# A change to a kernel

A Trainium2 kernel in raw Bass. Each change is traced through the code before it is run; then its result is given, and at the end why.

## The inputs

From the reference program:

~~~python
D_MODEL = 1024
BATCH = 1
SEQ = 512
DEPTH = 1
CHUNK = 64
ATT_HEADS = 8
ATT_KV_HEADS = 2
HEAD_DIM = 64
WINDOW = 128
WIN_CHUNKS = WINDOW // CHUNK
ATT_WIDTH = ATT_HEADS * HEAD_DIM
KV_WIDTH = ATT_KV_HEADS * HEAD_DIM
SSD_INNER = D_MODEL
SSD_HEAD_DIM = 64
SSD_HEADS = SSD_INNER // SSD_HEAD_DIM
SSD_GROUPS = 2
SSD_STATE = 64
CONV_WIDTH = 4
SSD_CONV_DIM = SSD_INNER + 2 * SSD_GROUPS * SSD_STATE
DT_MIN = 0.001
DT_MAX = 0.1
N_EXPERT_GROUPS = 4
EXPERTS_PER_GROUP = 8
N_EXPERTS = N_EXPERT_GROUPS * EXPERTS_PER_GROUP
TOP_K_INNER = 2
D_FF_EXPERT = 256
PLE_DIM = 256
LN_EPS = 1e-5
RMS_EPS = 1e-5
DN_ALPHA = (2 * DEPTH) ** 0.25
DN_BETA = (8 * DEPTH) ** -0.25
NEG_INF = -1e30
IN_PROJ_DIM = ATT_WIDTH + 2 * KV_WIDTH + SSD_INNER + SSD_CONV_DIM + SSD_HEADS + 2 * D_MODEL
kernel_name = 'hybrid_swa_ssd_hmoe_deepnorm'
~~~

The reference program's inputs, by name, type and shape:

~~~text
x: float32 [1, 512, 1024]
p: float32 [1, 1, 512, 256]
ln0_w: float32 [1024]
ln0_b: float32 [1024]
w_in: float32 [1, 1024, 5136]
b_gate: float32 [1, 2, 1024]
conv_w: float32 [1, 4, 1280]
conv_b: float32 [1, 1280]
dt_bias: float32 [1, 16]
a_log: float32 [1, 16]
d_skip: float32 [1, 16]
ssd_norm_w: float32 [1, 1024]
sinks: float32 [1, 8]
w_out_attn: float32 [1, 512, 1024]
w_out_ssd: float32 [1, 1024, 1024]
w_out: float32 [1, 1024, 1024]
ln1_w: float32 [1, 1024]
ln1_b: float32 [1, 1024]
w_router_group: float32 [1, 1024, 4]
b_router_group: float32 [1, 4]
w_router_expert: float32 [1, 1024, 32]
b_router_expert: float32 [1, 32]
w_exp_gate: float32 [1, 4, 8, 1024, 256]
w_exp_up: float32 [1, 4, 8, 1024, 256]
w_exp_down: float32 [1, 4, 8, 256, 1024]
w_ple: float32 [1, 256, 1024]
w_ple_gate: float32 [1, 1024, 1024]
b_ple_gate: float32 [1, 1024]
ln2_w: float32 [1, 1024]
ln2_b: float32 [1, 1024]
~~~

## The kernel

This version passes the check below. Parts that the changes do not touch are left out, as marked.

~~~python
from contextlib import ExitStack
import concourse.bass as bass
from concourse import mybir
ALU = mybir.AluOpType
ACT = mybir.ActivationFunctionType
F32 = mybir.dt.float32
F32R = mybir.dt.float32r
I32 = mybir.dt.int32
U32 = mybir.dt.uint32
AX = mybir.AxisListType
P = 128
D = 1024
S = 512
NT = S // P
KD = D // P
# ... lines 16 to 22 left out
PLE = 256
# ... lines 24 to 27 left out
SLOTS, SLOT = 12, 2048
CAP = 64
EXTRA = 2 * S // CAP - 1
# ... lines 31 to 36 left out
def stream_order(aps):
    w_in = aps["w_in"][0].rearrange("(k p) n -> p k n", p=P)
    def cols(c):
        return [(w_in[:, :, c:c + 256], slice(0, P), "kn", slice(0, 256))]
    out = [cols(COL_XBC + 256 * s) for s in range(5)]
    out += [cols(COL_KV)]
    for s in range(2):
        out.append([(w_in[:, :, 256 * g + 64 * (2 * s + j):][:, :, 0:64], slice(0, P), "kn",
                     slice(128 * j + 64 * g, 128 * j + 64 * g + 64)) for j in range(2) for g in range(2)])
# ... lines 46 to 51 left out
    for s in range(2):
        out.append([(woa[g, s], slice(64 * g, 64 * g + 64), "kN", slice(0, D)) for g in range(2)])
    def rows(w, s):
        return [(w[256 * s:256 * s + 256, :].rearrange("(k p) n -> p k n", p=P), slice(0, P), "kN",
                 slice(0, D))]
    out += [rows(aps["w_out_ssd"][0], s) for s in range(4)]
    out += [rows(aps["w_out"][0], s) for s in range(4)]
    assert len(out) == len(SLOT_OF)
    return out
SEQ_XBC, SEQ_KV, SEQ_Q, SEQ_Z, SEQ_WOA, SEQ_WOS, SEQ_WO = (0, 5, 6, 8, 20, 22, 26)
SEQ_GATE = (12, 14, 16, 18)
PROJ = 20
HI_OF = [(4, 5, 8, 9, 10, 11)[seq % 6] if seq < 12 else 4 + seq % 2 for seq in range(PROJ)]
H_SLOT = 6
SLOT_OF = [seq % 4 for seq in range(PROJ)] + [0, 1, 2, 3, 4, 5, 0, 1, 8, 9]
GATE_SLOT = 8
DVE_RESTS = (10, 14)
def uses():
    out = [("pe_xbc", 2 * s + 2) for s in range(5)] + [("pe_kv", 2)] + [("pe_q", 2), ("pe_q", 4)]
# ... lines 71 to 77 stand in the diff
EARLY = 4
AHEAD = 5
NO_TOKEN = 4 * ROWS
FAR = 4 * ROWS
LATE = {p: (((5 + p, 0),), ((5 + p, 1),), ()) for p in range(7)}
# ... lines 83 to 87 left out
def psum_plan(sems):
# ... lines 89 to 137 left out
    for c in range(NT):
# ... lines 139 to 151 left out
        unit(("yT", c), 2, ("yT_read", c + 1))
    for n in range(KD):
        unit(("ya", n), 1, ("ya_read", n + 1))
    for n in range(KD):
        unit(("ys", n), 1, ("ys_read", n + 1))
    for i in range(NT):
        for b in range(2):
            unit(("mix", i, b), 1, ("mix_read", 2 * i + b + 1))
# ... lines 160 to 189 left out
def block_kernel(nc, aps, out):
    with ExitStack() as ctx:
        def sem(name):
            return ctx.enter_context(nc.semaphore(name))
        with nc.sbuf_tensor("ring_r", [P, RING], F32R) as ring_r:
            with nc.sbuf_tensor("t_r", [P, 4096], F32R) as t_r:
                pass
            with nc.sbuf_tensor("arena_r", [P, ARENA], F32R) as arena_r:
                pass
        ring_words = ctx.enter_context(nc.sbuf_tensor("ring", [P, RING], F32))
        arena = ctx.enter_context(nc.sbuf_tensor("arena", [P, ARENA], F32))
        place = [0]
        def region(n):
            a = place[0]
            place[0] += n
            return a
        def at(base, n, parts=(0, P)):
            if base < RING:
                return ring_words[parts[0]:parts[0] + parts[1], base:base + n]
            return arena[parts[0]:parts[0] + parts[1], base - RING:base - RING + n]
        def shaped(base, pattern, rounded=False, **k):
            n = 1
            for v in k.values():
                n *= v
            if rounded:
                words = ring_r[:, base:base + n] if base < RING else arena_r[:, base - RING:base - RING + n]
            else:
                words = at(base, n)
            return words.rearrange(pattern, **k)
        R_RING = region(SLOTS * SLOT)
        R_T = region(4096)
        R_DT = region(2 * KD * 16)
        R_H, R_Z = region(4096), region(4096)
        R_X = region(5120)
        R_Y = region(2048)
        R_A = region(7168)
        ring = shaped(R_RING, "p (s k n) -> p s k n", s=SLOTS, k=KD, n=256)
        ringN = shaped(R_RING, "p (s k n) -> p s k n", s=SLOTS, k=2, n=D)
        h = shaped(R_H, "p (i n) -> p i n", i=NT, n=D)
        hT = shaped(R_T, "p (k t) -> p k t", k=KD, t=S)
        hT_hi = shaped(R_RING + H_SLOT * SLOT, "p (k t) -> p k t", True, k=KD, t=S)
        hT_lo = shaped(R_T, "p (k t) -> p k t", True, k=KD, t=S)
        ring_parts = shaped(R_RING, "p (s k n) -> p s k n", True, s=SLOTS, k=KD, n=256)
        sz = shaped(R_Z, "p (i n) -> p i n", i=NT, n=D)
        yT = shaped(R_Z, "p (i k t) -> p i k t", i=NT, k=KD, t=P)
        yT_hi = shaped(R_A, "p (i k t) -> p i k t", True, i=NT, k=KD, t=P)
        yT_lo = shaped(R_Z, "p (i k t) -> p i k t", True, i=NT, k=KD, t=P)
        wos_hi = [shaped(R_RING + s * SLOT, "p (k n) -> p k n", True, k=2, n=D) for s in (6, 7)]
        wos_hi += [t_r[:, s * SLOT:(s + 1) * SLOT].rearrange("p (k n) -> p k n", k=2) for s in (0, 1)]
# ... lines 239 to 244 stand in the diff
        vt = shaped(R_A + 2560, "p (i n) -> p i n", i=NT, n=P)
        vT = at(R_A + 6144, S)
        dtT = at(R_A + 6656, S, (0, 16))
        bias = shaped(R_A + 3072, "p (m w) -> p m w", m=8, w=256)
        prob = shaped(R_A + 5120, "p (m w) -> p m w", m=4, w=256)
        probT = shaped(R_A + 6144, "p (m w t) -> p m w t", m=4, w=2, t=P)
        ln_rows = at(R_A + 5120, 2 * D, (0, 1))
        ctanh = shaped(R_Z, "p (b t) -> p b t", b=2, t=S)
        xtok = at(R_A, D)
        xdt = at(R_A + 1024, D)
        xdec = at(R_A + 2048, D)
        y = at(R_A + 3072, D)
        lmat = shaped(R_A + 4096, "p (b m t) -> p b m t", b=2, m=4, t=P)
        state = at(R_A + 5120, 512)
        btok = at(R_A + 5632, P)
        cbm = shaped(R_A + 5760, "p (g t) -> p g t", g=2, t=P)
        tmp = at(R_A + 6016, D)
        A1w, A1b = at(R_A, D), at(R_A + 1024, D)
        bple = at(R_A + 2048, D)
        gact = shaped(R_RING + GATE_SLOT * SLOT, "p (n g t) -> p n g t", n=KD, g=2, t=S)
        gtmp = shaped(R_A + 5120, "p (b t) -> p b t", b=2, t=S)
        p_in = shaped(R_A + 6144, "p (i n) -> p i n", i=NT, n=PLE)
        pT = shaped(R_X + 4096, "p (k t) -> p k t", k=2, t=S)
        pgw = [shaped(r, "p (k n) -> p k n", k=KD, n=PS) for r in (R_A + 3072, R_Y, R_Z, R_Z + SLOT)]
        wple = shaped(R_X + 2048, "p (k n) -> p k n", k=2, n=D)
        pgt = shaped(R_A + 6144, "p (b t) -> p b t", b=4, t=PS)
        h1_words = shaped(R_Z, "p (i n) -> p i n", i=NT, n=D)
# ... lines 272 to 276 left out
        eact_wide = shaped(R_X + 1024, "p (b k n) -> p b n k", b=2, k=2, n=P)
        eact = shaped(R_X + 1024, "p (b n) -> p b n", b=2, n=FF)
        eth = shaped(R_X + 1024 + 2 * FF, "p (b n) -> p b n", b=2, n=FF)
        xg = shaped(R_A, "p (k n) -> p k n", k=KD, n=P)
        xgT = [shaped(r, "p (k t) -> p k t", k=KD, t=P) for r in (R_X, R_A + D)]
        first_hot = [shaped(R_A + D + 512 * c, "p (i r) -> p i r", i=NT, r=P) for c in range(2)]
        eactT = shaped(R_A + 5632, "p (b k t) -> p b k t", b=2, k=2, t=P)
        eout = shaped(R_A + 3072, "p (b n) -> p b n", b=2, n=D)
        last_rows, last_rowsT = (shaped(R_X + 4096 + 512 * j, "p (i r) -> p i r", i=NT, r=P) for j in range(2))
# ... lines 286 to 288 left out
        par_rows = at(R_A, P, (0, 74))
# ... lines 290 to 307 left out
        rw = [shaped(R_A + 5120 + NT * NE * j, "p (i n) -> p i n", i=NT, n=NE) for j in range(6)]
        upto = shaped(R_A + 5120 + NT * NE * 4, "p (i n) -> p i n", i=NT, n=NE)
        rv = [at(region(NT), NT) for _ in range(12)]
        iota_e = at(region(NE), NE)
        cnt = [at(R_A + 5888 + NE * j, NE) for j in range(6)]
        ctlf = at(region(EXTRA + 2), EXTRA + 2)
        second_half = shaped(R_A + 5120, "p (i r) -> p i r", i=NT, r=P)
# ... lines 315 to 321 left out
        info = ctx.enter_context(nc.sbuf_tensor("info", [P, ROWS // P, 2], I32))
        token_info = ctx.enter_context(nc.sbuf_tensor("token_info", [P, NT, 2, 2], I32))
        w_row = info[:, :, 0].bitcast(F32)
        row_info = info[:, :, :].rearrange("p q a -> p (q a)").bitcast(U32)
        storeU = ctx.enter_context(nc.sbuf_tensor("storeU", [P, PAIRS], U32))
        rowsU = ctx.enter_context(nc.sbuf_tensor("rowsU", [P, 2 * NT], U32))
        first_row = at(R_DT + P, NE)
        above = at(R_DT + P + NE, S // CAP - 1)
# ... lines 330 to 333 left out
        first_token = ctx.enter_context(nc.sbuf_tensor("first_token", [P, 2], U32))
        ctl = ctx.enter_context(nc.sbuf_tensor("ctl", [P, EXTRA + 2], I32))
# ... lines 336 to 338 left out
        h1_dram = nc.dram_tensor("h1_rows", [S, D], F32).ap()
        slot_in = [sem(f"slot_in{s}") for s in range(SLOTS)]
        s_aT_mm = sem("aT_mm")
        s_aT_sb = sem("aT_sb")
        s_acs_exp = sem("acs_exp")
        s_act_stats = sem("act_stats")
        s_act_sums = sem("act_sums")
        s_ah_ready = sem("ah_ready")
# ... lines 347 to 353 stand in the diff
        s_conv_read = sem("conv_read")
        s_ctl_ready = sem("ctl_ready")
        s_ctanh_done = sem("ctanh_done")
        s_dist_in = sem("dist_in")
# ... lines 358 to 369 left out
        s_h1_ready = sem("h1_ready")
        s_first_read = sem("first_read")
        s_h1_st = sem("h1_st")
# ... lines 373 to 388 left out
        s_ln_in = sem("ln_in")
        s_m_ready = sem("m_ready")
        s_mix_read = sem("mix_read")
        s_mix_ready = sem("mix_ready")
        s_nmax_ready = sem("nmax_ready")
# ... lines 394 to 400 stand in the diff
        s_pe_cb = sem("pe_cb")
        s_pe_dt = sem("pe_dt")
        s_pe_g = sem("pe_g")
        s_pe_h1T = sem("pe_h1T")
# ... lines 405 to 408 left out
        s_pe_mix = sem("pe_mix")
# ... lines 410 to 422 left out
        s_pe_ya = sem("pe_ya")
        s_pe_yd = sem("pe_yd")
        s_pe_yo = sem("pe_yo")
        s_pe_ys = sem("pe_ys")
# ... lines 427 to 443 left out
        s_small_in = sem("small_in")
# ... lines 445 to 447 left out
        s_w_hi = sem("w_hi")
        s_w_lo = sem("w_lo")
        s_wdt_split = sem("wdt_split")
        s_hT_hi = sem("hT_hi")
        s_wsmall_in = sem("wsmall_in")
        s_xT_mm = sem("xT_mm")
        s_xdec_ready = sem("xdec_ready")
        s_xdt_ready = sem("xdt_ready")
# ... lines 456 to 463 stand in the diff
        s_y_ready = sem("y_ready")
        s_ya_read = sem("ya_read")
        s_yd_read = sem("yd_read")
        s_yo_read = sem("yo_read")
        s_ys_read = sem("ys_read")
        s_z_read = sem("z_read")
        s_zeroed = sem("zeroed")
        sems = {x.name: x for x in (
# ... lines 472 to 474 left out
            s_yd_read, s_yo_read, s_ys_read, s_z_read, s_pe_g, s_pe_kv, s_pe_mix,
            s_pe_q, s_pe_xbc, s_pe_ya, s_pe_ys, s_pe_z)}
        x_in = [sem(f"x_in{i}") for i in range(NT)]
        y_gath = [sem(f"y_gath{i}") for i in range(NT)]
        pgw_in = [sem(f"pgw_in{b}") for b in range(2)]
# ... lines 480 to 482 left out
        def bank(key, n=512, banks=1):
            b = plan[key][0]
            flat = psum[:, b:b + banks, :].rearrange("p b n -> p (b n)")
            return flat[:, 0:n]
# ... lines 487 to 491 left out
        p_v = aps["p"][0, 0].rearrange("(i p) n -> p i n", p=P)
        out_v = out[0].rearrange("(i p) n -> i p n", p=P)
        def landings(slot, seq):
            return sum(len(loads[q]) for q in range(seq + 1) if SLOT_OF[q] == slot)
        def arrived(eng, seq):
            eng.wait_ge(slot_in[SLOT_OF[seq]], 16 * landings(SLOT_OF[seq], seq))
        def w_parts(seq):
            return ring_parts[:, HI_OF[seq]], ring_parts[:, SLOT_OF[seq]]
# ... lines 500 to 509 left out
        def _(sp):
            for j, name in enumerate(("ln0_w", "ln0_b")):
                sp.dma_start(ln_rows[:, D * j:D * (j + 1)], aps[name].rearrange("(a n) -> a n", a=1)).then_inc(s_ln0_in, 16)
            for i in range(NT):
                sp.dma_start(h[:, i, :], x_v[:, i, :]).then_inc(x_in[i], 16)
            for seq, parts in enumerate(loads):
                slot = SLOT_OF[seq]
                if seq >= 4:
                    name, value = FREED[seq - 4]
                    sp.wait_ge(sems[name], value)
                for src, rows, kind, columns in parts:
                    view = (ring if kind == "kn" else ringN)[rows, slot, :, columns]
                    sp.dma_start(view, src).then_inc(slot_in[slot], 16)
                if seq == 3:
                    sp.dma_start(w_dt, aps["w_in"][0].rearrange("(k p) n -> p k n", p=P)[:, :, COL_DT:COL_DT + 16])\
                        .then_inc(s_wsmall_in, 16)
                    sp.dma_start(w_rt[:, :, 0:NG], aps["w_router_group"][0].rearrange("(p k) n -> p k n", p=P))\
                        .then_inc(s_wsmall_in, 16)
                    sp.dma_start(w_rt[:, :, NG:36], aps["w_router_expert"][0].rearrange("(p k) n -> p k n", p=P))\
                        .then_inc(s_wsmall_in, 16)
            w_pg = aps["w_ple_gate"][0].rearrange("(p k) n -> p k n", p=P)
            def gate_slice(s):
                sp.dma_start(pgw[s], w_pg[:, :, PS * s:PS * (s + 1)]).then_inc(pgw_in[s % 2], 16)
            def weights_in(p, places):
                for half in range(2):
                    for w, t in ((0, wg), (1, wu), (2, wd)):
                        if 3 * half + w not in places:
                            continue
                        slot = expert_slot(p % 2, half, w)
                        if p < 2:
                            name, value = MOE_FREED[slot]
# ... lines 541 to 567 stand in the diff
                sp.wait_ge(s_y_mm, p - 1)
                weights_in(p, (2, 5))
            sp.wait_ge(s_ctl_ready, 1)
            pairs = sp.value_load(ctl[0:1, EXTRA + 1:EXTRA + 2], min_val=0, max_val=MORE_PAIRS)
            with sp.Fori(0, MORE_PAIRS) as j:
                with sp.If(pairs > j):
                    sp.wait_ge(s_y_mm, j + LAST)
                    sp.wait_ge(s_pe_pl, 4 * NT)
                    sp.dma_start(h1_again, h1_dram.rearrange("(i p) (k n) -> p i k n", p=P, k=KD)).then_inc(s_h1_st, 16)
                    for half in range(2):
                        e = sp.value_load(ctl[0:1, bass.ds(j * 2 + half, 1)], min_val=0, max_val=NE - 1)
                        for w, t in ((0, wg), (1, wu)):
                            src = t[bass.ds(e, 1)].rearrange("a (p k) f -> p (a k) f", p=P)
                            slot = expert_slot(0, half, w)
                            sp.dma_start(ring[:, slot], src).then_inc(slot_in[slot], 16)
                        src = wd[bass.ds(e, 1)].rearrange("a (p k) n -> p (a k) n", p=P)
                        slot = expert_slot(0, half, 2)
                        sp.dma_start(ringN[:, slot], src).then_inc(slot_in[slot], 16)
                sp.nop()
        @block.gpsimd
        def _(pool):
            steps = [0]
            def link(ins):
                steps[0] += 1
                ins.then_inc(s_pool_step, 1)
                pool.wait_ge(s_pool_step, steps[0])
# ... lines 594 to 609 left out
            zt = shaped(R_Y, "p (r n) -> p r n", r=2, n=D)
# ... lines 611 to 618 left out
            def rest(seq):
                hi, lo = w_parts(seq)
                pool.wait_ge(s_w_hi, seq + 1)
                g.tensor_tensor(lo, ring[:, SLOT_OF[seq]], hi.bitcast(F32), ALU.subtract).then_inc(s_w_lo, 1)
# ... lines 623 to 628 left out
            for dst, name in ((dt_bias, "dt_bias"), (a_row, "a_log"), (dskip, "d_skip"), (sink, "sinks"),
                              (rbias[:, 0:NG], "b_router_group"), (rbias[:, NG:36], "b_router_expert")):
                pool.dma_start(dst, aps[name].broadcast_to([P, dst.shape[1]])).then_inc(s_small_in, 16)
# ... lines 632 to 638 left out
            pool.wait_ge(s_w_lo, DVE_RESTS[1])
            for seq in range(DVE_RESTS[1], PROJ):
# ... lines 641 to 649 left out
                       allow_small_or_imprecise_dtypes=True).then_inc(s_consts, 1)
            g.iota(first_row, pattern=[[CAP, NE]], base=0, channel_multiplier=0,
                   allow_small_or_imprecise_dtypes=True).then_inc(s_consts, 1)
            g.iota(above, pattern=[[CAP, S // CAP - 1]], base=CAP, channel_multiplier=0,
                   allow_small_or_imprecise_dtypes=True).then_inc(s_consts, 1)
# ... lines 655 to 664 stand in the diff
                g.indirect_dma_start(
                    out=xg.rearrange("p k n -> p (k n)"), out_offset=None, in_=h1_dram,
                    in_offset=bass.IndirectOffsetOnAxis(ap=tokens, axis=0),
                    bounds_check=S - 1, oob_is_err=False).then_inc(s_xg_in, 16)
            pool.wait_ge(s_h1_st, 16 * NT)
# ... lines 670 to 687 left out
            for p in range(LAST):
                if p == LAST - 1:
                    pool.wait_ge(s_pe_pl, 4 * NT)
                    for dst, name in ((w_ln2, "ln2_w"), (b_ln2, "ln2_b")):
                        pool.dma_start(dst, aps[name].broadcast_to([P, D])).then_inc(s_ln_in, 16)
# ... lines 693 to 710 left out
            pool.wait_ge(s_ln_in, 64)
            last_normed(base[:, NT - 1, :], w_ln2, b_ln2, 1)
        @block.tensor
        def _(pe):
            mm, tr = nc.tensor.matmul, nc.tensor.transpose
            def opened(key, n=512, banks=1):
                for s, v in plan[key][1]:
                    pe.wait_ge(s, v)
                return bank(key, n, banks)
# ... lines 720 to 725 left out
            for j, key in enumerate(("ln0_w", "ln0_b")):
                o = opened(key, D, 2)
                for b in range(2):
                    t = mm(o[:, 512 * b:512 * b + 512], ones[0:1, :], ln_rows[:, D * j + 512 * b:D * j + 512 * b + 512],
# ... lines 730 to 732 left out
            tr(opened("par")[:, 0:74], par_rows, ident[0:74, 0:74]).then_inc(s_pe_par, 1)
            def h_turned(i):
                pe.wait_ge(s_h_ready, i + 1)
                for b in range(2):
                    o = opened(("hT", i, b))
# ... lines 738 to 741 left out
            def thrice(o, w_hi, w_lo, h_hi, h_lo, first, last, h_stationary=False):
                for j, (a, b) in enumerate(((w_hi, h_hi), (w_hi, h_lo), (w_lo, h_hi)) if not h_stationary else
                                           ((h_hi, w_hi), (h_hi, w_lo), (h_lo, w_hi))):
                    t = mm(o, a, b, start=(first and j == 0), stop=(last and j == 2))
                return t
            def proj(o, seq, columns, signal):
                pe.wait_ge(s_w_lo, seq + 1)
                w_hi, w_lo = w_parts(seq)
                for k in range(KD):
                    t = thrice(o, w_hi[:, k, columns], w_lo[:, k, columns], hT_hi[:, k, :], hT_lo[:, k, :],
                               k == 0, k == KD - 1)
                t.then_inc(signal, 1)
            def proj_tokens(o, seq, columns, i):
                pe.wait_ge(s_w_lo, seq + 1)
                w_hi, w_lo = w_parts(seq)
                ts = slice(i * P, (i + 1) * P)
                for k in range(KD):
                    t = thrice(o, w_hi[:, k, columns], w_lo[:, k, columns], hT_hi[:, k, ts], hT_lo[:, k, ts],
                               k == 0, k == KD - 1, h_stationary=True)
                return t
            def tile_of(n):
                return slice((n % 2) * P, (n % 2 + 1) * P)
            def proj_half(o, seq, columns, half):
                pe.wait_ge(s_hT_read, 4 * half + 4)
                pe.wait_ge(s_w_lo, seq + 1)
                w_hi, w_lo = w_parts(seq)
                ts = slice(2 * P * half, 2 * P * (half + 1))
# ... lines 769 to 829 left out
            def attend(n):
# ... lines 831 to 835 left out
                o = opened(("av", n), 256)
                for m in range(4):
                    g = (m // 2) * HD
                    for w in range(kt):
                        t = mm(o[g:g + HD, (m % 2) * P:(m % 2 + 1) * P], vt[:, i - kt + 1 + w, g:g + HD],
# ... lines 841 to 843 left out
            def gate():
                g = next(gate_units)
                n, b = gate_of(g)
                proj(opened(("g", g)), SEQ_GATE[n // 2] + b, tile_of(n), s_pe_g)
# ... lines 848 to 858 left out
            def chunk_in(c):
                ts = slice(c * P, (c + 1) * P)
                o = opened(("xt", c), D, 2)
                for k in range(KD):
                    t = tr(o[:, k * P:(k + 1) * P], xs[:, k, ts], ident)
                t.then_inc(s_pe_xt, 1)
                o = opened(("cb", c), D, 2)
                tr(o[:, 0:P], xs[:, 8, ts], ident)
                for g in range(2):
                    gs = slice(64 * g, 64 * g + 64)
                    mm(o[:, P + g * 512:2 * P + g * 512], xs[gs, 8, ts], xs[gs, 9, ts], start=True, stop=True)
                mm(o[:, 256:272], upper, dta[:, c, :], start=True, stop=True)
                mm(o[:, 272:288], ones, dta[:, c, :], start=True, stop=True).then_inc(s_pe_cb, 1)
            chunk_in(0)
            for c in range(NT):
                ts = slice(c * P, (c + 1) * P)
                def seg(q):
                    o = opened(("seg", c, q))
                    for m in range(4):
                        hh = 4 * q + m
                        t = mm(o[:, m * P:(m + 1) * P], dta[:, c, hh:hh + 1].broadcast_to([P, P]), upper,
# ... lines 880 to 884 left out
                if c:
                    o = opened(("yo", c), D, 2)
                    pe.wait_ge(s_st_read, c)
                    for g in range(2):
                        gs = slice(64 * g, 64 * g + 64)
                        t = mm(o[:, g * 512:(g + 1) * 512], xs[gs, 9, ts], state[gs, :], start=True, stop=True)
                    t.then_inc(s_pe_yo, 1)
                o = opened(("yd", c), D, 2)
                pe.wait_ge(s_xdt_ready, c + 1)
                for q in range(4):
                    pe.wait_ge(s_m_ready, 4 * c + q + 1)
                    for m in range(4):
                        hh = 4 * q + m
                        t = mm(o[:, hh * SP:(hh + 1) * SP], lmat[:, q % 2, m, :], xdt[:, hh * SP:(hh + 1) * SP],
# ... lines 899 to 902 left out
                if c < NT - 1:
                    o = opened(("st", c))
                    pe.wait_ge(s_xdec_ready, c + 1)
                    pe.wait_ge(s_cb_act, c + 1)
                    for g in range(2):
                        gs = slice(64 * g, 64 * g + 64)
                        t = mm(o[gs, :], btok[:, gs], xdec[:, g * 512:(g + 1) * 512], start=True, stop=True)
# ... lines 910 to 915 left out
                o = opened(("yT", c), D, 2)
# ... lines 917 to 920 left out
            for s in range(2):
                arrived(pe, SEQ_WOA + s)
            for n in range(KD):
                o = opened(("ya", n))
                for j in range(4):
# ... lines 926 to 932 stand in the diff
                    s, c = k // 2, slice(n * P, (n + 1) * P)
                    pe.wait_ge(s_w_lo, PROJ + s + 1)
# ... lines 935 to 952 stand in the diff
                    t = tr(o[:, i * P:(i + 1) * P], p_in[:, i, kk * P:(kk + 1) * P], ident)
                t.then_inc(s_pe_pT, 1)
            def route(o, i):
                pe.wait_ge(s_wsmall_in, 16 * 3)
                pe.wait_ge(s_h1T_read, i + 1)
                for k in range(KD):
                    t = mm(o[:, 36 * i:36 * i + 36], h1T[:, i, k, :], w_rt[:, k, :], start=(k == 0),
                           stop=(k == KD - 1))
                return t
            for i in range(NT):
                pe.wait_ge(s_h1_ready, i + 1)
                o = opened(("h1T", i), D, 2)
# ... lines 965 to 967 left out
                if i == 1:
                    logits = opened("rt", NT * 36)
# ... lines 970 to 976 left out
            def ple_half(n, half):
                s, i = divmod(n, NT)
                if half == 0:
                    pe.wait_ge(pgw_in[s % 2], 16 * (s // 2 + 1))
# ... lines 981 to 984 left out
                for k in range(4 * half, 4 * half + 4):
                    mm(ple_bank(n)[:, 0:PS], h1T[:, i, k, :], pgw[s][:, k, :], start=(k == 0), stop=(k == KD - 1))
                if half:
                    for k in range(2):
                        t = mm(ple_bank(n)[:, PS:2 * PS], pT[:, k, i * P:(i + 1) * P], wple[:, k, PS * s:PS * (s + 1)],
                               start=(k == 0), stop=(k == 1))
                    t.then_inc(s_pe_pl, 1)
            def rows_turned_in(p):
                pe.wait_ge(s_xg_in, 16 * p + 16)
                for b in range(2):
                    if p == 0:
                        o = opened(("xf", b))
# ... lines 997 to 1004 left out
            for n in range(EARLY):
                opened(("pl", n))
                ple_half(n, 0)
                ple_half(n, 1)
                if n == RANKS_AFTER:
                    pe.wait_ge(s_sel_ready, 1)
                    o = opened("rk", 160)
                    flat = lambda t, a, b: t[:, a:b, :].rearrange("p i n -> p (i n)")
                    mm(o[:, 0:128], upstrict, flat(rw[0], 0, NT), start=True, stop=False)
                    mm(o[:, 32:128], ones, flat(upto, 0, NT - 1), start=False, stop=True)
                    t = mm(o[:, 128:160], ones, flat(upto, NT - 1, NT), start=True, stop=True)
                    t.then_inc(s_pe_rk, 1)
                if n > RANKS_AFTER:
                    pe.wait_ge(s_onehot_ready, 2 * (n - 1))
                    o = opened(("first", n - 2), 2)
                    for i in range(NT):
                        for c in range(2):
                            t = mm(o, first_hot[c][:, i, :], tokw[:, i, c, :], start=(i == c == 0), stop=(i == NT - 1 and c == 1))
# ... lines 1023 to 1026 left out
            sides = [slice(half * CAP, (half + 1) * CAP) for half in range(2)]
            def gathered(o, k):
                for i in range(NT):
                    t = mm(o, h1_again[:, i, k, :], more_hot[:, i, :], start=(i == 0), stop=(i == NT - 1))
                return t
            def gate_up(former, parity, copied):
# ... lines 1033 to 1036 left out
                for k in range(KD):
                    for half in range(2):
                        s = expert_slot(parity, half, 0)
                        t = mm(psum[sides[half], parity, :], xgT[parity][:, k, sides[half]], ring[:, s:s + 2, k, :],
# ... lines 1041 to 1099 left out
            with pe.Fori(0, MORE_PAIRS) as j:
                with pe.If(pairs > j):
                    pe.wait_ge(s_onehot_ready, j + 5)
                    pe.wait_ge(s_h1_st, j * 16 + 16 * NT + 16)
# ... lines 1104 to 1130 left out
            pe.wait_ge(s_ln_in, 64)
# ... lines 1132 to 1136 left out
        def _(act):
            A = nc.scalar.activation
            def copy(dst, src):
                return nc.scalar.copy(dst, src)
# ... lines 1141 to 1163 left out
            copy(par[:, 66:74], bank("par")[:, 66:74]).then_inc(s_par_read, 1)
            def part(seq):
# ... lines 1166 to 1169 left out
                copy(w_parts(seq)[0], ring[:, SLOT_OF[seq]]).then_inc(s_w_hi, 1)
            for i in range(NT):
                if i < 3:
                    part(i)
                for b in range(2):
                    act.wait_ge(s_pe_hT, 2 * i + b + 1)
                    copy(hT_hi[:, 4 * b:4 * b + 4, i * P:(i + 1) * P],
                         bank(("hT", i, b)).rearrange("p (k t) -> p k t", k=4)).then_inc(s_hT_hi, 1)
            act.wait_ge(s_wsmall_in, 16 * 3)
            copy(w_dt_hi, w_dt).then_inc(s_wdt_split, 1)
# ... lines 1180 to 1187 left out
            copy(dtT, bank("dtT")[0:16]).then_inc(s_dtT_read, 1)
            part(8)
            act.wait_ge(s_pe_kv, 1)
            copy(kT, bank("k")).then_inc(s_kv_read, 1)
            act.wait_ge(s_pe_kv, 2)
            copy(vT, bank("vT")).then_inc(s_kv_read, 1)
            part(9)
            act.wait_ge(s_par_read, 1)
            for j in range(4):
                act.wait_ge(s_pe_q, j + 1)
                copy(qT[:, j, :], bank(("q", j))).then_inc(s_q_read, 1)
# ... lines 1199 to 1204 left out
            copy(vt, bank("v").rearrange("p (i n) -> p i n", i=NT)).then_inc(s_kv_read, 1)
# ... lines 1206 to 1219 left out
            def probs_out(n):
# ... lines 1221 to 1224 left out
                copy(probT[:, :, 0:w, :], bank(("pt", n), D, 2).rearrange("p (m w t) -> p m w t", m=4, w=2)[:, :, 0:w, :])\
                    .then_inc(s_pt_read, 1)
            def attn_out(n):
# ... lines 1228 to 1231 left out
                copy(yaT[:, 2 * hf:2 * hf + 2, i * P:(i + 1) * P], bank(("av", n), 256).rearrange("p (j t) -> p j t", j=2))\
# ... lines 1233 to 1242 left out
            def gate_tanh(g):
# ... lines 1244 to 1249 left out
                if g % 2 and 14 + g // 2 < PROJ:
                    part(14 + g // 2)
            for c in range(NT):
# ... lines 1253 to 1255 left out
                copy(xtok, bank(("xt", c), D, 2)).then_inc(s_xt_read, 1)
# ... lines 1257 to 1260 left out
                copy(btok, o[:, 0:P])
# ... lines 1262 to 1270 left out
            act.wait_ge(s_pe_g, 2 * KD)
            for s in range(4):
                arrived(act, SEQ_WOS + s)
                copy(wos_hi[s], ringN[:, SLOT_OF[SEQ_WOS + s]]).then_inc(s_w_hi, 1)
# ... lines 1275 to 1281 stand in the diff
            for i in range(NT):
                act.wait_ge(s_pe_h1T, i + 1)
                copy(h1T[:, i], bank(("h1T", i), D, 2).rearrange("p (k t) -> p k t", k=KD))\
                    .then_inc(s_h1T_read, 1)
# ... lines 1286 to 1293 left out
            def rows_copy(p, buf, first):
                for b in range(2):
                    act.wait_ge(s_xT_mm, p * 2 + 1 + b)
                    src = bank(("xf", b)) if first else psum[:, 2 + 5 * b, :]
                    copy(xgT[buf][:, 4 * b:4 * b + 4, :], src.rearrange("p (k t) -> p k t", k=4)).then_inc(s_xgT_sb, 1)
# ... lines 1299 to 1301 left out
            def act_copy(turned, u, signal):
                act.wait_ge(*turned)
                copy(eactT[:, u % 2], psum[:, 3, 0:256].rearrange("p (k t) -> p k t", k=2)).then_inc(signal, 1)
            def rows_turned(rowsT, turned, signal):
                act.wait_ge(*turned)
                copy(rowsT, psum[:, 6, :].rearrange("p (i r) -> p i r", i=NT)).then_inc(signal, 1)
            def out_copy(made, stores, u, signal):
# ... lines 1309 to 1311 left out
                copy(eout[:, u % 2, 0:512], psum[:, 4, :]).then_inc(signal, 1)
# ... lines 1313 to 1345 left out
            for i in range(2):
                act.wait_ge(s_last_added, i + 1)
                tile_stats(base[:, i, :], i, h1_words[:, i, :])
# ... lines 1349 to 1357 left out
        def _(dve):
            v = nc.vector
            steps, counts = [0], {}
            def link(ins):
                steps[0] += 1
                ins.then_inc(s_dve_step, 1)
                dve.wait_ge(s_dve_step, steps[0])
# ... lines 1365 to 1367 left out
            def rsqrt(dst, src, t):
                link(v.tensor_scalar(dst.bitcast(I32), src.bitcast(I32), -0.5, float(0x5F3759DF), ALU.mult, ALU.add))
                for _ in range(3):
                    link(v.tensor_tensor(t, dst, dst, ALU.mult))
                    link(v.scalar_tensor_tensor(t, t, -0.5, src, ALU.mult, ALU.mult))
                    link(v.scalar_tensor_tensor(dst, t, 1.5, dst, ALU.add, ALU.mult))
            def normed(x, w, b, out, signal):
# ... lines 1375 to 1379 left out
                link(v.scalar_tensor_tensor(x, x, mv[:, 0:1], w, ALU.subtract, ALU.mult))
# ... lines 1381 to 1396 left out
            def h_rest(i):
                for b in range(2):
                    dve.wait_ge(s_hT_hi, 2 * i + b + 1)
                    o = (slice(None), slice(4 * b, 4 * b + 4), slice(i * P, (i + 1) * P))
                    v.tensor_tensor(hT_lo[o], bank(("hT", i, b)).rearrange("p (k t) -> p k t", k=4),
                                    hT_hi[o].bitcast(F32), ALU.subtract).then_inc(s_hT_read, 1)
# ... lines 1403 to 1425 left out
            v.tensor_tensor(w_dt_lo, w_dt, w_dt_hi.bitcast(F32), ALU.subtract).then_inc(s_wdt_split, 1)
# ... lines 1427 to 1455 left out
            dve.wait_ge(s_small_in, 16 * 6)
# ... lines 1457 to 1516 left out
            def rest_half(seq, part):
                hi, lo = w_parts(seq)
                ks = slice(4 * part, 4 * part + 4)
                if part == 0:
                    dve.wait_ge(s_w_lo, seq)
                    dve.wait_ge(s_w_hi, seq + 1)
                ins = v.tensor_tensor(lo[:, ks], ring[:, SLOT_OF[seq], ks], hi[:, ks].bitcast(F32), ALU.subtract)
                if part == 1:
                    ins.then_inc(s_w_lo, 1)
# ... lines 1526 to 1534 left out
            def out_t(c):
                dve.wait_ge(s_pe_yT, c + 1)
                v.tensor_tensor(yT[:, c], bank(("yT", c), D, 2).rearrange("p (k t) -> p k t", k=KD),
# ... lines 1538 to 1540 left out
            for c in range(NT):
# ... lines 1542 to 1550 left out
                v.tensor_tensor(acs[:, 3, :], o[:, 272:288], acs[:, 0, :], ALU.subtract)\
# ... lines 1552 to 1557 left out
                def seg(q):
# ... lines 1559 to 1561 left out
                    for m in range(4):
                        ins = v.tensor_scalar(lmat[:, q % 2, m, :], bank(("seg", c, q))[:, m * P:(m + 1) * P],
                                              acs[:, 0, 4 * q + m:4 * q + m + 1], 0.0, ALU.subtract, ALU.min)
# ... lines 1565 to 1600 left out
                if c < NT - 1:
                    dve.wait_ge(s_pe_st, c + 1)
                    if c:
                        for g in range(2):
                            gs = slice(64 * g, 64 * g + 64)
# ... lines 1606 to 1618 left out
                                                op0=ALU.mult, op1=ALU.add, accum_out=mv[:, g:g + 1]))
                link(v.tensor_scalar(mv[:, 2:4], mv[:, 0:2], RMS_EPS, None, ALU.add))
                rsqrt(mv[:, 4:6], mv[:, 2:4], mv[:, 6:8])
                v.tensor_tensor(y.rearrange("p (g n) -> p g n", g=2), y.rearrange("p (g n) -> p g n", g=2),
                                     mv[:, 4:6].unsqueeze(2).broadcast_to([P, 2, 512]), ALU.mult)\
# ... lines 1624 to 1629 stand in the diff
                v.tensor_tensor(wos_lo[s], ringN[:, SLOT_OF[SEQ_WOS + s]], wos_hi[s].bitcast(F32), ALU.subtract)\
                    .then_inc(s_w_lo, 1)
            dve.wait_ge(s_g_read, 2 * KD)
            dve.wait_ge(s_pe_yT, NT)
            wos_rest(0)
            wos_rest(1)
            for n in range(KD):
                dve.wait_ge(s_pe_ya, n + 1)
# ... lines 1638 to 1645 stand in the diff
                dve.wait_ge(s_ya_read, n + 1)
                dve.wait_ge(s_pe_ys, n + 1)
                if n:
                    dve.wait_ge(s_mix_ready, n)
                v.scalar_tensor_tensor(gtmp[:, n % 2, :], gact[:, n, 1, :], 1.0, bank(("ys", n)), ALU.add,
                                            ALU.mult)\
                    .then_inc(s_ys_read, 1)
# ... lines 1653 to 1659 stand in the diff
                for b in range(2):
                    dve.wait_ge(s_pe_mix, 2 * i + b + 1)
                    hb = h[:, i, 512 * b:512 * b + 512]
                    v.scalar_tensor_tensor(hb, bank(("mix", i, b)), 0.5, hb, ALU.mult, ALU.add)\
                        .then_inc(s_mix_read, 1)
                    dve.wait_ge(s_mix_read, seen(s_mix_read))
                normed(h[:, i, :], A1w, A1b, h1[:, i], s_h1_ready)
# ... lines 1667 to 1684 left out
            link(v.tensor_tensor(gl, gl, along(rv[0], NG), ALU.subtract))
# ... lines 1686 to 1693 left out
            v.tensor_tensor(rv[4], rv[4], rv[3], ALU.subtract)\
# ... lines 1695 to 1711 left out
            def ple_sum(n):
                s = n // NT
                dve.wait_ge(s_pe_pl, n + 1)
                v.tensor_tensor(pgt[:, n % 4, :], ple_bank(n)[:, 0:PS], bple[:, PS * s:PS * (s + 1)], ALU.add)\
                    .then_inc(s_pg_read, 1)
                dve.wait_ge(s_pg_read, seen(s_pg_read))
            def ple_out(n):
                s, i = divmod(n, NT)
                dve.wait_ge(s_pg_tanh, n + 1)
                v.scalar_tensor_tensor(pgt[:, n % 4, :], pgt[:, n % 4, :], 1.0, ple_bank(n)[:, PS:2 * PS], ALU.add,
                                       ALU.mult).then_inc(s_pp_read, 1)
                dve.wait_ge(s_pp_read, seen(s_pp_read))
                dve.wait_ge(s_ah1_ready, i + 1)
                hs = slice(PS * s, PS * (s + 1))
# ... lines 1726 to 1732 stand in the diff
            ranks, count = bank("rk", 128).rearrange("p (i n) -> p i n", i=NT), bank("rk", 160)[:, 128:160]
            per_e = lambda r: r.unsqueeze(1).broadcast_to([P, NT, NE])
            oh12, both = (shaped(R_A + 5120 + NT * NE * j, "p (c i n) -> p c i n", c=2, i=NT, n=NE) for j in (1, 3))
            def rows_by_choice(out):
# ... lines 1737 to 1748 left out
            steps_over = both.rearrange("p c i n -> p (c i n)")[:, 0:NE * (S // CAP - 1)].rearrange("p (e b) -> p e b", e=NE)
            link(v.tensor_tensor(steps_over, count.unsqueeze(2).broadcast_to([P, NE, S // CAP - 1]),
                                 above.unsqueeze(1).broadcast_to([P, NE, S // CAP - 1]), ALU.is_gt))
            link(v.tensor_reduce(more, steps_over, AX.X, ALU.add))
            for half in range(2):
                q = slice(half * CAP, (half + 1) * CAP)
# ... lines 1755 to 1772 left out
            link(v.tensor_tensor(jump, csum, more, ALU.subtract))
            link(v.tensor_scalar(jump, jump, float(NE - 1), float(CAP), ALU.add, ALU.mult))
            link(v.tensor_tensor(jump, jump, first_row, ALU.subtract))
# ... lines 1776 to 1793 left out
            link(v.tensor_scalar(pair_of, iota_e[:, 0:MORE_PAIRS], 2.0, csum[:, NE - 1:NE], ALU.mult, ALU.subtract))
# ... lines 1795 to 1884 left out
def kernel(**inputs):
# ... lines 1886 to 1891 left out
    for name in _INS:
        a = _np.ascontiguousarray(inputs[name])
        arrays[f"in_{name}_dram"] = a
        aps[name] = nc.dram_tensor(f"in_{name}_dram", a.shape, _mybir.dt.from_np(a.dtype), kind="ExternalInput").ap()
# ... lines 1896 to 1899 left out
~~~

## The check

Each version is built for the chip and then run in the instruction-level simulator with its race detector on. The run must end, and the outputs must be finite and agree with the reference within bounds. A version can fail by a data race, a semaphore race, a deadlock, NaN or inf, wrong values, a read of memory that it has not written, or a refusal by the build. The simulator fills memory that was never written with NaN and refuses most reads of bytes that still belong to an earlier tile. The race detector takes semaphore waits and drains, with what follows from them, as order. Queue order serves between TensorE's matmuls and transposes, except in the row-tile case below; on another engine it does not order a compute instruction's write after an earlier compute instruction's read, whatever the distance. It also counts as data races, when nothing orders them, two engines on one PSUM bank and 32-partition quadrant, reads included; two matmuls from different row tiles of one tiling mode into one bank and quadrant; and two Pool instructions in which different Q7 cores both read or both write the same 16 partitions, the cores being counted from each operand's start partition. A wait on an engine's compute instruction covers its earlier compute instructions. Most reads of SBUF or PSUM bytes last written under another tensor's name are refused, padding included.

## Change 1, to the kernel above

~~~diff
--- before.py
+++ after.py
@@ -71,7 +71,7 @@
     return out + [("pe_z", 2 * s + 2) for s in range(4)] + [("pe_g", 2 * s + 2) for s in range(8)]
 USED = uses()
 FREED = USED[:PROJ - 4] + [USED[q] for q in (16, 17, 18, 19, 18, 19)] + [("pe_ya", KD)] * 2 + [("ys_read", 2), ("ys_read", 4)]
-MOE_FREED = ([("pe_mix", 2 * NT)] * 2 + [("pe_ys", KD)] * 6 + [("pe_mix", 2 * NT)] * 2 + [("ys_read", KD)] * 2)
+MOE_FREED = [("pe_ys", KD) if slot in (4, 5, 6, 7) else ("pe_mix", 2 * NT) for slot in range(12)]
 RING = SLOTS * SLOT
 ARENA = 28512
 RANKS_AFTER = 1
@@ -239,6 +239,12 @@
         wos_lo = [shaped(R_RING + s * SLOT, "p (k n) -> p k n", True, k=2, n=D) for s in range(2, 6)]
         xs = shaped(R_X, "p (n t) -> p n t", n=NX, t=S)
         mixT = shaped(R_X, "p (n t) -> p n t", n=KD, t=S)
+        mix_hi = shaped(R_RING + 10 * SLOT, "p (n t) -> p n t", True, n=KD, t=S)
+        mix_lo = shaped(R_X, "p (n t) -> p n t", True, n=KD, t=S)
+        ringN_r = shaped(R_RING, "p (s k n) -> p s k n", True, s=SLOTS, k=2, n=D)
+        wo_hi = [[shaped(r, "p (a n) -> p (a n)", True, a=1, n=D) for r in pair] for pair in (
+            (R_Y, R_Y + D), (R_X + 4096, R_A + 4096), (R_RING + 2 * SLOT, R_RING + 2 * SLOT + D),
+            (R_RING + 3 * SLOT, R_RING + 3 * SLOT + D))]
         yaT = shaped(R_Y, "p (j t) -> p j t", j=4, t=S)
         qT = shaped(R_A, "p (j t) -> p j t", j=4, t=S)
         kT = at(R_A + 2048, S)
@@ -347,7 +353,6 @@
         s_av_read = sem("av_read")
         s_ah1_ready = sem("ah1_ready")
         s_base_ready = sem("base_ready")
-        s_bple_in = sem("bple_in")
         s_cb_act = sem("cb_act")
         s_cb_dve = sem("cb_dve")
         s_consts = sem("consts")
@@ -394,7 +399,6 @@
         s_onehot_ready = sem("onehot_ready")
         s_out_st = sem("out_st")
         s_pT_read = sem("pT_read")
-        s_p_in = sem("p_in")
         s_par_in = sem("par_in")
         s_par_read = sem("par_read")
         s_pe_av = sem("pe_av")
@@ -456,8 +460,8 @@
         s_xgT_sb = sem("xgT_sb")
         s_xt_read = sem("xt_read")
         s_yT_read = sem("yT_read")
-        s_yT_hi = sem("yT_hi")
-        s_yT_lo = sem("yT_lo")
+        s_part_hi = sem("part_hi")
+        s_part_lo = sem("part_lo")
         s_y_act = sem("y_act")
         s_y_dve = sem("y_dve")
         s_y_mm = sem("y_mm")
@@ -541,27 +545,28 @@
                             sp.wait_ge(sems[name], value)
                         src = t[p * 2 + half].rearrange("(p k) f -> p k f", p=P)
                         sp.dma_start((ringN if w == 2 else ring)[:, slot], src).then_inc(slot_in[slot], 16)
-            sp.wait_ge(s_pe_ya, KD)
-            gate_slice(1)
-            weights_in(0, (2, 3, 4, 5))
+            weights_in(0, (4, 5))
             weights_in(1, (0, 1))
-            sp.wait_ge(s_ys_read, KD)
-            gate_slice(0)
-            weights_in(1, (4, 5))
-            for i in range(NT - 1):
+            def rows_out(i):
                 sp.wait_ge(s_h1_ready, i + 1)
                 sp.dma_start(h1_dram[i * P:(i + 1) * P], h1_words[:, i, :]).then_inc(s_h1_st, 16)
+            rows_out(0)
+            rows_out(1)
             sp.wait_ge(s_pe_mix, 2 * NT)
+            gate_slice(0)
             sp.dma_start(wple, aps["w_ple"][0].rearrange("(k p) n -> p k n", p=P)).then_inc(s_wsmall_in, 16)
             weights_in(0, (0, 1))
-            sp.wait_ge(s_h1_ready, NT)
-            sp.dma_start(h1_dram[3 * P:4 * P], h1_words[:, 3, :]).then_inc(s_h1_st, 16)
-            weights_in(1, (2, 3))
+            rows_out(2)
+            weights_in(0, (2, 3))
+            rows_out(3)
+            gate_slice(1)
+            weights_in(1, (2, 3, 4, 5))
             sp.wait_ge(s_h1_st, 16 * NT)
             sp.wait_ge(s_ah1_ready, NT)
             sp.wait_ge(s_pe_h1T, NT)
-            gate_slice(2)
-            gate_slice(3)
+            for s in (2, 3):
+                sp.wait_ge(pgw_in[s % 2], 16)
+                gate_slice(s)
             for p in range(2, PAIRS):
                 sp.wait_ge(s_gu_mm, p - 1)
                 weights_in(p, (0, 1, 3, 4))
@@ -655,10 +660,21 @@
             g.iota(row_of, pattern=[[-CAP, 2]], base=0, channel_multiplier=1,
                    allow_small_or_imprecise_dtypes=True).then_inc(s_consts, 1)
             pool.wait_ge(s_pe_yT, NT)
-            pool.dma_start(p_in, p_v).then_inc(s_p_in, 16)
+            pool.dma_start(p_in, p_v).then_inc(s_small_in, 16)
+            def out_rest(s):
+                pool.wait_ge(s_w_lo, PROJ + 4 + s)
+                pool.wait_ge(s_w_hi, PROJ + 4 + s + 1)
+                lo = ringN_r[:, SLOT_OF[SEQ_WO + s]]
+                w = lo.bitcast(F32)
+                link(g.tensor_tensor(lo[:, 0], w[:, 0], wo_hi[s][0].bitcast(F32), ALU.subtract))
+                g.tensor_tensor(lo[:, 1], w[:, 1], wo_hi[s][1].bitcast(F32), ALU.subtract).then_inc(s_w_lo, 1)
+            out_rest(0)
+            out_rest(1)
             pool.wait_ge(s_pe_ys, KD)
-            for dst, name, landed in ((A1w, "ln1_w", s_ln_in), (A1b, "ln1_b", s_ln_in), (bple, "b_ple_gate", s_bple_in)):
+            for dst, name, landed in ((A1w, "ln1_w", s_ln_in), (A1b, "ln1_b", s_ln_in), (bple, "b_ple_gate", s_small_in)):
                 pool.dma_start(dst, aps[name].broadcast_to([P, D])).then_inc(landed, 16)
+            out_rest(2)
+            out_rest(3)
             def rows_fetched(p):
                 pool.wait_ge(s_xT_mm, 2 * p)
                 tokens = row_info[:, 2 * p + 1:2 * p + 2] if p >= 2 else first_token[:, p:p + 1]
@@ -926,7 +942,7 @@
                     s = SLOT_OF[SEQ_WOA + j // 2]
                     t = mm(o, ringN[:, s, j % 2, n * P:(n + 1) * P], yaT[:, j, :], start=(j == 0), stop=(j == 3))
                 t.then_inc(s_pe_ya, 1)
-            pe.wait_ge(s_yT_lo, NT)
+            pe.wait_ge(s_part_lo, NT)
             for n in range(KD):
                 o = opened(("ys", n)).rearrange("p (i t) -> p i t", i=NT)
                 for k in range(KD):
@@ -935,18 +951,26 @@
                     t = thrice(o, wos_hi[s][:, k % 2, c], wos_lo[s][:, k % 2, c], yT_hi[:, :, k, :], yT_lo[:, :, k, :],
                                k == 0, k == KD - 1)
                 t.then_inc(s_pe_ys, 1)
-            pe.wait_ge(s_mix_ready, KD)
-            for s in range(4):
-                arrived(pe, SEQ_WO + s)
-            for i in range(NT):
-                for b in range(2):
-                    o = opened(("mix", i, b))
-                    for k in range(KD):
-                        s = SLOT_OF[SEQ_WO + k // 2]
-                        t = mm(o, mixT[:, k, i * P:(i + 1) * P], ringN[:, s, k % 2, b * 512:(b + 1) * 512],
-                               start=(k == 0), stop=(k == KD - 1))
-                    t.then_inc(s_pe_mix, 1)
-            pe.wait_ge(s_p_in, 16)
+            def mixed(i, b, k):
+                ts, c = slice(i * P, (i + 1) * P), slice(b * 512, (b + 1) * 512)
+                return thrice(bank(("mix", i, b)), wo_hi[k // 2][k % 2][:, c],
+                              ringN_r[:, SLOT_OF[SEQ_WO + k // 2], k % 2, c], mix_hi[:, k, ts], mix_lo[:, k, ts],
+                              k == 0, k == KD - 1, h_stationary=True)
+            for i, b in ((0, 0), (0, 1), (1, 0), (1, 1)):
+                opened(("mix", i, b))
+            for k in range(KD):
+                pe.wait_ge(s_part_lo, NT + k + 1)
+                pe.wait_ge(s_w_lo, PROJ + 4 + k // 2 + 1)
+                for i, b in ((0, 0), (0, 1), (1, 0), (1, 1)):
+                    t = mixed(i, b, k)
+                    if k == KD - 1:
+                        t.then_inc(s_pe_mix, 1)
+            for i, b in ((2, 0), (2, 1), (3, 0), (3, 1)):
+                opened(("mix", i, b))
+                for k in range(KD):
+                    t = mixed(i, b, k)
+                t.then_inc(s_pe_mix, 1)
+            pe.wait_ge(s_small_in, 16 * 8)
             for kk in range(2):
                 o = opened(("pT", kk))
                 for i in range(NT):
@@ -1275,7 +1299,27 @@
             act.wait_ge(s_pe_yT, NT)
             for c in range(NT):
                 act.wait_ge(s_yT_read, c + 1)
-                copy(yT_hi[:, c], yT[:, c]).then_inc(s_yT_hi, 1)
+                copy(yT_hi[:, c], yT[:, c]).then_inc(s_part_hi, 1)
+            def out_part(s):
+                arrived(act, SEQ_WO + s)
+                w = ringN[:, SLOT_OF[SEQ_WO + s]]
+                copy(wo_hi[s][0], w[:, 0])
+                copy(wo_hi[s][1], w[:, 1]).then_inc(s_w_hi, 1)
+            def mix_part(n):
+                act.wait_ge(s_mix_ready, n + 1)
+                act.wait_ge(s_ys_read, 6 if n < 4 else KD)
+                copy(mix_hi[:, n, :], mixT[:, n, :]).then_inc(s_part_hi, 1)
+            out_part(0)
+            out_part(1)
+            for n in range(4):
+                mix_part(n)
+            act.wait_ge(s_pe_ys, KD)
+            out_part(2)
+            mix_part(4)
+            mix_part(5)
+            out_part(3)
+            mix_part(6)
+            mix_part(7)
             for kk in range(2):
                 act.wait_ge(s_pe_pT, kk + 1)
                 copy(pT[:, kk, :], bank(("pT", kk))).then_inc(s_pT_read, 1)
@@ -1624,6 +1668,9 @@
                     .then_inc(s_y_ready, 1)
                 dve.wait_ge(s_y_ready, seen(s_y_ready))
             out_t(NT - 1)
+            def mix_rest(n):
+                dve.wait_ge(s_part_hi, NT + n + 1)
+                v.tensor_tensor(mix_lo[:, n, :], mix_lo[:, n, :].bitcast(F32), mix_hi[:, n, :].bitcast(F32), ALU.subtract).then_inc(s_part_lo, 1)
             def wos_rest(s):
                 dve.wait_ge(s_w_lo, PROJ + s)
                 dve.wait_ge(s_w_hi, PROJ + s + 1)
@@ -1638,8 +1685,8 @@
                 v.scalar_tensor_tensor(mixT[:, n, :], gact[:, n, 0, :], 1.0, bank(("ya", n)), ALU.add, ALU.mult)\
                     .then_inc(s_ya_read, 1)
                 if n < NT:
-                    dve.wait_ge(s_yT_hi, n + 1)
-                    v.tensor_tensor(yT_lo[:, n], yT[:, n], yT_hi[:, n].bitcast(F32), ALU.subtract).then_inc(s_yT_lo, 1)
+                    dve.wait_ge(s_part_hi, n + 1)
+                    v.tensor_tensor(yT_lo[:, n], yT[:, n], yT_hi[:, n].bitcast(F32), ALU.subtract).then_inc(s_part_lo, 1)
                 if n < 2:
                     wos_rest(2 + n)
             for n in range(KD):
@@ -1653,7 +1700,11 @@
                 dve.wait_ge(s_ys_read, n + 1)
                 v.tensor_tensor(mixT[:, n, :], mixT[:, n, :], gtmp[:, n % 2, :], ALU.add)\
                     .then_inc(s_mix_ready, 1)
-            dve.wait_ge(s_mix_ready, KD)
+                if n >= 6:
+                    mix_rest(2 * (n - 6))
+                    mix_rest(2 * (n - 6) + 1)
+            for n in range(4, KD):
+                mix_rest(n)
             dve.wait_ge(s_ah_ready, NT)
             dve.wait_ge(s_ln_in, 32)
             for i in range(NT):
@@ -1726,7 +1777,7 @@
                 v.scalar_tensor_tensor(base[:, i, hs], pgt[:, n % 4, :], 0.5, base[:, i, hs], ALU.mult, ALU.add)\
                     .then_inc(s_base_ready, 1)
                 dve.wait_ge(s_base_ready, seen(s_base_ready))
-            dve.wait_ge(s_bple_in, 16)
+            dve.wait_ge(s_small_in, 16 * 8)
             ple_sum(0)
             dve.wait_ge(s_pe_rk, 1)
             dve.wait_ge(s_consts, 13)
~~~

### Trace

1. The diff, hunk by hunk.
- `MOE_FREED`: slots 4 to 7 free at `pe_ys` 8, all others at `pe_mix` 8.
- New views: `mix_hi` (ring slots 10, 11), `mix_lo` (R_X), `ringN_r`, `wo_hi` (R_Y; R_X+4096 and R_A+4096; slot 2; slot 3).
- `s_bple_in` and `s_p_in` removed; `s_yT_hi/lo` become `s_part_hi/lo`.
- SP: expert loads, `gate_slice` and `h1_dram` stores reordered; a `pgw_in` wait added.
- Pool: `p_in` and `bple` count on `s_small_in`; `out_rest` writes the low part of `w_out` in place.
- PE: the mix matmul becomes `thrice`; the `p_in` wait becomes `s_small_in >= 128`.
- ACT: `out_part`, `mix_part`.
- DVE: `mix_rest`; `dve.wait_ge(s_mix_ready, KD)` removed; the `bple` wait becomes `s_small_in >= 128`.

2. Slots. SEQ_WO = 26, so `w_out` sits in `SLOT_OF[26..29]` = 0, 1, 8, 9. `gact` spans slots 8 to 11, two n per slot. The loads for seq 26, 27 wait on `FREED[22], FREED[23]` = `pe_ya` 8; those for seq 28, 29 on `ys_read` 2 and 4.

3. `s_w_hi` and `s_w_lo`. The wos copies bring `s_w_hi` to 24, `out_part(s)` to 25+s, matching `PROJ + 4 + s + 1`. `wos_rest(0..3)` brings `s_w_lo` to 24. `out_rest(s)` waits for 24+s before adding one, so DVE's and Pool's increments form one chain. PE at k = 7 waits 20+4+3+1 = 28, given by `out_rest(3)`. The counts agree.

4. `s_part_hi` and `s_part_lo`. ACT gives 1..4 for yT and 5..12 for mix; `mix_rest(n)` waits 5+n. DVE gives 1..4, then 5..12; PE waits 5+k. Each has one producing engine.

5. `s_small_in`. Pool's six small DMAs give 96, and DVE waits `16 * 6`. Can the new `p_in` increment help to meet that wait? It is issued after `pool.wait_ge(s_pe_yT, NT)`. PE's yT transposes follow the chunk loop, where they depend on DVE's `xdt_ready` and `m_ready`, and those come after line 1456 in DVE's stream. So 96 is passed before `p_in` issues. The waits at 128 need all eight DMAs, the final total; none waits at 112. The Trainium skill, DMA: Bandwidth & Descriptors, warns of partial counts on a shared semaphore, and a full total is not one.

6. Does the order deadlock? ACT `mix_part(0)` needs `mix_ready` 1 and `ys_read` 6. DVE reaches these in trips n = 0..5, which contain no `mix_rest`. At n = 6, `mix_rest(0), (1)` need `part_hi` 5, 6, available. At n = 7, `mix_rest(2), (3)` need only `ys_read` 6. `mix_part(4..7)` need `ys_read` 8, given at n = 7 before its `mix_rest` calls. `out_part(2)` needs seq 28, freed at `ys_read` 2. PE's last `ys` depends on no mix work. The bank waits of `opened` are in lines left out. The printed lines hold no cycle.

7. `mix_hi` over `gact`. `mix_hi[:, n]` for n < 4 is slot 10, holding `gact` n = 4, 5. The last read is `ys` n = 5, closed by `ys_read >= 6`. For n ≥ 4 it is slot 11, closed by `KD`. The g = 0 reads in the `ya` loop precede these on DVE and are covered by the same wait.

8. `mix_lo` in place. `mix_rest(n)` writes R_X block n after ACT has read it (`part_hi`), and ACT waited `mix_ready` n+1, so DVE's own add is ordered through ACT. This also replaces the removed `s_mix_ready` wait. The read names `arena_r` while `mixT` was written through `arena`. The two are aliases at one address, since `arena_r` follows `ring_r` and closes `t_r` first. How the name check treats them is not printed. `out_rest` reads `ring_r` bytes that the DMA wrote through `ringN`, which is the `ring` tensor. The check refuses most reads of "bytes last written under another tensor's name". This needs a closer test.

9. The name test. Existing splits read the full value under the name that wrote it: `rest` reads `ring[:, SLOT_OF[seq]]`, `wos_rest` reads `ringN[...]`, the yT split reads `yT[:, n]`. Only the high part is read as `hi.bitcast(F32)`, and ACT wrote that under the rounded name. The new code differs:
- `out_rest`: `w = lo.bitcast(F32)` with `lo = ringN_r[:, slot]`. A bitcast changes the dtype, not the tensor, so the operand is `ring_r`. The last writer of slot 0 is `sp.dma_start(view, src)` with `view = ringN[...]`, tensor `ring`. `ringN` is built without `rounded`. ACT's `out_part(0)` only reads slot 0 and writes R_Y.
- `mix_rest`: the first input is `mix_lo[:, n, :].bitcast(F32)`, tensor `arena_r`; the last writer is DVE's add into `mixT`, tensor `arena`.
Both reads meet bytes last written under the other name. No line rewrites slot 0 or R_X block n under the rounded name beforehand. This holds on every schedule.

10. When is the first such read? `out_rest(0)` runs once `w_lo` is 24 and `w_hi` is 25, during the `ya`/`ys` phase. `mix_rest(0)` comes later, at DVE trip n = 6.

11. Is a race met earlier? `out_part(0)` writes R_Y, which is `yaT`, read by PE's `ya` matmuls. `arrived(act, 26)` follows a load that waited `pe_ya` 8, closing it; ACT's own `yaT` writes precede those matmuls. `wo_hi[1][0]` at R_X+4096 is `xs` blocks 8, 9, last read by PE in the chunk loop and covered by `act.wait_ge(s_pe_yT, NT)`. `wo_hi[1][1]` at R_A+4096..5120 was `lmat`, finished by then. It lies clear of `yT_hi` (R_A..4096) and `gtmp` (from 5120). Slots 2, 3 hold `wos_lo`, closed by `act.wait_ge(s_pe_ys, KD)`. The two Pool instructions share partition 0 as start and are linked.

12. Remaining places. ACT writes `pT` at R_X+4096 after `pe_pT`, which follows all mix matmuls in PE order. `gate_slice(0)` covers R_A+3072..5120 and `wple` R_X+2048, both after `pe_mix` 8. `gate_slice(1)` into R_Y comes later still. `weights_in(0, (4, 5))` waits through `MOE_FREED`; `expert_slot` is left out. Slots 10, 11 now wait `pe_mix`, as `mix_hi` needs. The added `pgw_in` wait keeps PE's wait for 16 unambiguous. The mix banks are placed in lines left out. The F32R operands of `mixed` are SBUF with 128 stationary and 512 moving columns, which is legal.

13. Weighing. Counts and orderings close in the printed lines. The certain fault is the read under the wrong name: Pool's `out_rest(0)` reads slot 0 as `ring_r` after the DMA wrote it as `ring`, and `mix_rest` repeats this on `arena_r`. A conflict among the four mix banks opened together is only possible and would come later. The forecast is a refused read in `out_rest(0)`.

Verdict before the run: it reads memory that it has not written, or goes out of bounds (chance of passing: 10 in 100).

### Result

The version read memory that it had not written, or went out of bounds.

~~~text
RuntimeError: Attempt to read data for sbuf tensor ring_r (id: 6) accessed memory that's potentially conflicting with
  - ring (line 199, 
~~~

## Trying a fix

Step 9 found it. The cut message names `ring_r`, last written as `ring`: in `out_rest`, `w = lo.bitcast(F32)` keeps `ringN_r`'s name over DMA-written words. `mix_rest` repeats the slip, `arena_r` over `arena`. Each repair reads under the writer's name and keeps the rounded output.

~~~diff
--- before.py
+++ after.py
@@ -666,5 +666,5 @@
                 pool.wait_ge(s_w_hi, PROJ + 4 + s + 1)
                 lo = ringN_r[:, SLOT_OF[SEQ_WO + s]]
-                w = lo.bitcast(F32)
+                w = ringN[:, SLOT_OF[SEQ_WO + s]]
                 link(g.tensor_tensor(lo[:, 0], w[:, 0], wo_hi[s][0].bitcast(F32), ALU.subtract))
                 g.tensor_tensor(lo[:, 1], w[:, 1], wo_hi[s][1].bitcast(F32), ALU.subtract).then_inc(s_w_lo, 1)
@@ -1671,5 +1671,5 @@
             def mix_rest(n):
                 dve.wait_ge(s_part_hi, NT + n + 1)
-                v.tensor_tensor(mix_lo[:, n, :], mix_lo[:, n, :].bitcast(F32), mix_hi[:, n, :].bitcast(F32), ALU.subtract).then_inc(s_part_lo, 1)
+                v.tensor_tensor(mix_lo[:, n, :], mixT[:, n, :], mix_hi[:, n, :].bitcast(F32), ALU.subtract).then_inc(s_part_lo, 1)
             def wos_rest(s):
                 dve.wait_ge(s_w_lo, PROJ + s)
~~~

Both subtractions now read the words as `ring` and `arena`, the names under which the DMA and DVE wrote them, as `rest` and `wos_rest` already do. Addresses, outputs, waits and counts stay as they were, so the patch itself adds little risk. What the early stop hid remains open: the four `mix` banks opened together and the reordered expert loads rest on left-out lines. The printed orderings close, so a pass is more likely than not. Chance of passing: 70 in 100.

The patched version was refused by the build.

~~~text
DOES NOT COMPILE: (TensorTensor: I-446)Source Kernel "kernel:"File "kernel.py",line 669 [INTERNAL_ERROR] [NCC_IBIR228] State buffer allocation failed: total size of tensors that need to be allocated in state buffer to execute I-446 exceeds state buffer per-partition capacity.
Total accessed bytes per partition: 310664
Tensor details:
ring: 98304 Bytes per Partition and total of: 12582912 Bytes in SB
arena_r: 114048 Bytes per Partition and total of: 14598144 Bytes in SB
ring_r: 98304 Bytes per Partition and total of: 12582912 Bytes in SB
SB partition size: 229376
[cut]
~~~

### A second try, on top of the first

The first try's cause held, but its patch fell short: the simulation was not reached. The verifier adds whole tensors per instruction. In `out_rest(0)`, `ring` 98304, `ring_r` 98304 and `arena_r` 114048 make 310656 of the 310664 bytes reported, above 229376. The patch set this off by bringing in `ring` beside the two rounded names. `mix_rest` would follow: `arena` and `arena_r` at 114048 each plus `ring_r` make 326400. The read names must stay, so the rounded arena operands need smaller tensors, as `t_r` already is. From the regions, R_X begins 12544 words into the arena, R_X+4096 at 16640, R_Y at 17664 and R_A+4096 at 23808. Tensors placed there keep every address, and all their writers are F32R.

~~~diff
--- before.py
+++ after.py
@@ -195,4 +195,8 @@
             with nc.sbuf_tensor("t_r", [P, 4096], F32R) as t_r:
                 pass
+            with nc.sbuf_tensor("to_x_r", [P, 12544], F32R), nc.sbuf_tensor("mix_lo_r", [P, 4096], F32R) as mix_lo_r, \
+                    nc.sbuf_tensor("wo_xy_r", [P, 3 * D], F32R) as wo_xy_r, \
+                    nc.sbuf_tensor("to_a_r", [P, 4096], F32R), nc.sbuf_tensor("wo_a_r", [P, D], F32R) as wo_a_r:
+                pass
             with nc.sbuf_tensor("arena_r", [P, ARENA], F32R) as arena_r:
                 pass
@@ -241,9 +245,9 @@
         mixT = shaped(R_X, "p (n t) -> p n t", n=KD, t=S)
         mix_hi = shaped(R_RING + 10 * SLOT, "p (n t) -> p n t", True, n=KD, t=S)
-        mix_lo = shaped(R_X, "p (n t) -> p n t", True, n=KD, t=S)
+        mix_lo = mix_lo_r[:, 0:KD * S].rearrange("p (n t) -> p n t", n=KD)
         ringN_r = shaped(R_RING, "p (s k n) -> p s k n", True, s=SLOTS, k=2, n=D)
-        wo_hi = [[shaped(r, "p (a n) -> p (a n)", True, a=1, n=D) for r in pair] for pair in (
-            (R_Y, R_Y + D), (R_X + 4096, R_A + 4096), (R_RING + 2 * SLOT, R_RING + 2 * SLOT + D),
-            (R_RING + 3 * SLOT, R_RING + 3 * SLOT + D))]
+        wo_hi = [[wo_xy_r[:, D:2 * D], wo_xy_r[:, 2 * D:3 * D]], [wo_xy_r[:, 0:D], wo_a_r[:, 0:D]]]
+        wo_hi += [[shaped(r, "p (a n) -> p (a n)", True, a=1, n=D) for r in pair] for pair in (
+            (R_RING + 2 * SLOT, R_RING + 2 * SLOT + D), (R_RING + 3 * SLOT, R_RING + 3 * SLOT + D))]
         yaT = shaped(R_Y, "p (j t) -> p j t", j=4, t=S)
         qT = shaped(R_A, "p (j t) -> p j t", j=4, t=S)
~~~

`out_rest` now totals at most 98304 + 98304 + 12288 = 208896 bytes, and `mix_rest` 16384 + 114048 + 98304 = 228736. The latter leaves 640 bytes, enough for the 8 unexplained ones. Writers and readers share each new name. The offsets rest on consecutive placement, which `t_r` and `arena_r` already use; the unused spacer tensors are new. The bank plan and expert loads have still not been run, so some doubt remains. Chance of passing: 72 in 100.

The patched version passed the check.

The pass confirms that the renamed reads and the smaller tensors suffice together; the second read and its tensor were not tested alone, and nothing ran on a chip. The same bytes are read at the same addresses in the same order, so only the checks are satisfied. No overlap is given up. The first forecast's "adds little risk" was false: the added tensor name brought the build's refusal. No other printed split needs mending.

## Why change 1 failed

The check decides the case: most reads of bytes last written under another tensor's name are refused, these two among them. A bitcast changes the dtype and keeps the tensor. The passing kernel was protected because `rest`, `wos_rest` and the yT split read the full value through the view that had written it, and only the high part through a rounded view.

The first try showed a second rule. The build adds up the full size of every SBUF tensor that one instruction names, aliases included, and refuses a sum above one partition's capacity. The failing version's new subtractions met that rule because each named at most `ring_r` and `arena_r`; where one named both, naming the writer as well added a third large tensor. The yT split stays within it by using only `arena` and `arena_r`.

The bytes are written and ordered: Pool waits `s_w_hi` 25, given after `arrived(act, SEQ_WO + s)`. By the code, only the checker objects to the name, and the repair satisfies it without changing which bytes are read.

The trace in hindsight. Step 9 decided it, and step 10 placed the read in `out_rest(0)` ahead of `mix_rest(0)`; the message, naming `ring_r` and not `arena_r`, agrees. Step 5 says that PE's yT transposes "follow the chunk loop", while the printed indentation of `o = opened(("yT", c), D, 2)` puts them inside it, which leaves its conclusion unchanged. The result settles step 8's doubt: two names at one address are allowed, but a read like `out_rest`'s, under one name of bytes last written under the other, is refused. Steps 6 and 12 rested on left-out lines (the waits of `opened`, `expert_slot`, the mix banks), and step 5 on left-out lines of the chunk loop. The failing run stopped before most of these, and the patched version then ran through them without a fault. The trace did not weigh the sizes of the tensors that one instruction names, which the failing version kept within the limit and the first try did not.

To carry over. Where the same bytes have two tensor names, check that each read goes through the tensor that last wrote those bytes; `.bitcast(F32)` on the rounded view keeps the rounded tensor's name. Then add up the full per-partition sizes of all SBUF tensors that the instruction names, aliases included, and compare the sum with one partition's capacity.
